# A change to a kernel

A Trainium2 kernel in Tile for eight cores. Each change is traced through the code before it is run; then its result is given, and at the end why.

## The inputs

From the reference program:

~~~python
D_MODEL = 1024
BATCH = 1
SEQ = 1024
DEPTH = 2
CHUNK = 64
N_META = 16
EPS = 1e-6
GLA_HEADS = 4
GLA_DV = D_MODEL // 2 // GLA_HEADS
GLA_DK = GLA_DV // 2
GLA_LOWRANK = 16
GLA_TAU = 16.0
FOX_DH = 64
FOX_HEADS = D_MODEL // 2 // FOX_DH
Q_BLOCK = 128
FORGET_BIAS_INIT = 4.0
D_FF = 128 * (-(-8 * D_MODEL // (3 * 128)))
CONV_W = 3
GLA_WIDTH = GLA_HEADS * GLA_DV
FOX_WIDTH = FOX_HEADS * FOX_DH
MIX_WIDTH = GLA_WIDTH + FOX_WIDTH
IN_SIZES = (GLA_HEADS * GLA_DK, GLA_HEADS * GLA_DK, GLA_WIDTH, GLA_WIDTH, GLA_LOWRANK,
            FOX_WIDTH, FOX_WIDTH, FOX_WIDTH, FOX_HEADS)
N_IN = sum(IN_SIZES)
kernel_name = "hymba_style_gla_fox_convffn_streaming"
_drawn_inputs = setup_float32
def setup_float32(seed: int = 0) -> dict:
    key = jax.random.key(0)
    ks = jax.random.split(key, 16)
    def nrm(k, shape, scale):
        return jax.random.normal(k, shape, jnp.float32) * scale
    return {
        'x': nrm(ks[0], (BATCH, SEQ, D_MODEL), 1.0),
        'meta_tokens': nrm(ks[1], (N_META, D_MODEL), 1.0),
        'attn_norm': 1.0 + nrm(ks[2], (DEPTH, D_MODEL), 0.02),
        'w_in': nrm(ks[3], (DEPTH, D_MODEL, N_IN), D_MODEL ** -0.5),
        'w_alpha_up': nrm(ks[4], (DEPTH, GLA_LOWRANK, GLA_HEADS * GLA_DK), GLA_LOWRANK ** -0.5),
        'b_alpha': nrm(ks[5], (DEPTH, GLA_HEADS * GLA_DK), 0.1),
        'b_forget': FORGET_BIAS_INIT + nrm(ks[6], (DEPTH, FOX_HEADS), 0.5),
        'gla_norm': 1.0 + nrm(ks[7], (DEPTH, GLA_WIDTH), 0.02),
        'fox_norm': 1.0 + nrm(ks[8], (DEPTH, FOX_WIDTH), 0.02),
        'w_out': nrm(ks[9], (DEPTH, MIX_WIDTH, D_MODEL), MIX_WIDTH ** -0.5),
        'ffn_norm': 1.0 + nrm(ks[10], (DEPTH, D_MODEL), 0.02),
        'w_up': nrm(ks[11], (DEPTH, D_MODEL, 2 * D_FF), D_MODEL ** -0.5),
        'conv_w': nrm(ks[12], (DEPTH, CONV_W, 2 * D_FF), CONV_W ** -0.5),
        'conv_b': nrm(ks[13], (DEPTH, 2 * D_FF), 0.02),
        'w_down': nrm(ks[14], (DEPTH, D_FF, D_MODEL), D_FF ** -0.5),
        'final_norm': 1.0 + nrm(ks[15], (D_MODEL,), 0.02),
    }
def setup_float32(seed=0):
    import zlib
    import numpy as np
    out = dict(_drawn_inputs(seed))
    spreads = {}
    factors = {'gla_norm': 5.837,
     'fox_norm': 3.224,
     'ffn_norm': 3.241,
     'conv_b': 3.03,
     'final_norm': 2.872}
    for name, (base, spread) in spreads.items():
        noise = np.random.default_rng([zlib.crc32(name.encode()), seed]).standard_normal(out[name].shape)
        drawn = base * np.exp(spread * noise) if base else spread * noise
        out[name] = __import__('jax').numpy.asarray(drawn.astype(out[name].dtype))
    for name, factor in factors.items():
        out[name] = (out[name] * factor).astype(out[name].dtype)
    return out
def setup_inputs():
    return {k: jnp.asarray(v).astype(jnp.bfloat16) for k, v in setup_float32(0).items()}
~~~

## The kernel

This version passes the check below. Parts that the changes do not touch are left out, as marked.

~~~python
import numpy as np
import ml_dtypes
import concourse.bass as bass
import concourse.tile as tile
from concourse import mybir
F32 = mybir.dt.float32
BF = mybir.dt.bfloat16
ACT = mybir.ActivationFunctionType
ALU = mybir.AluOpType
AX = mybir.AxisListType
D = 1024
FF = 2816
EPS = 1e-6
NEG = -1e30
META, HALO, OWN, T = 0, 16, 20, 148
GQ, GK, GV, GR, GL, FQ, FK, FV, FG = 0, 256, 512, 1024, 1536, 1552, 2064, 2576, 3088
# ... lines 17 to 54 left out
def kernel(tc, ins, outs):
    nc = tc.nc
    V, S, P, PE = nc.vector, nc.scalar, nc.gpsimd, nc.tensor
# ... lines 58 to 68 left out
    with ExitStack() as es:
        cst = es.enter_context(tc.sbuf_pool(name="cst", bufs=1))
        wp = es.enter_context(tc.sbuf_pool(name="wp", bufs=RING))
        rot = es.enter_context(tc.sbuf_pool(name="rot", bufs=3))
        ps = es.enter_context(tc.psum_pool(name="ps", bufs=5))
        pacc = es.enter_context(tc.psum_pool(name="pacc", bufs=1))
        def pt(shape, dt=F32):
            return ps.tile(shape, dt, tag="ps", name="ps")
# ... lines 77 to 79 left out
        cb = cst.tile([128, 1152], BF, name="cb")
# ... lines 81 to 108 left out
        ident = cb[:, 0:128]
        o1024 = cb[:, 128:256]
        triu = cb[:, 256:384]
        mqk = cb[:, 384:512]
        mkq = cb[:, 512:640]
        o128 = cb[:, 640:768]
        wnorm = cb[:, 768:896]
        sel = cb[:, 896:1024]
        m0, m1 = c32[:, 0:1], c32[:, 1:2]
        mlt = c32[:, 2:10]
        keep = c32[:, 16:312]
        keep8 = c32[:, 312:328]
        h = cst.tile([128, 8, T], F32, name="h")
        xn = cst.tile([128, 8, T], BF, name="xn")
        va = cst.tile([128, 9, 128], BF, name="va")
        pm = cst.tile([128, 528], BF, name="pm")
        mt = cst.tile([128, 8, 9], F32, name="mt")
        nmm = cst.tile([128, 1], BF, name="nmm")
        zt = cst.tile([128, 312], F32, name="zt")
        yg = cst.tile([128, 4, T], BF, name="yg")
        ee = cst.tile([128, 2, T], F32, name="ee")
        epsb = cst.tile([128, 1], F32, name="epsb")
        s1 = cst.tile([67, 8, 3, T], BF, name="s1")
        s2 = cst.tile([64, 8, T], BF, name="s2")
        ytok = cst.tile([128, 1024], BF, name="ytok")
# ... lines 134 to 139 stand in the diff
        vrows(nc.gpsimd, 1, 0, vec2("ffn_norm"), 16)
        vrows(nc.gpsimd, 1, 16, vec2("conv_b"), 88)
        vrows(nc.gpsimd, 1, 104, ins["final_norm"].rearrange("(b p) -> b p", p=128), 8)
        cw = ins["conv_w"].rearrange("i j (b p) -> (i j b) p", p=128)
        vrows(nc.gpsimd, 2, 0, cw[0:128, :], 128)
        vrows(nc.gpsimd, 3, 0, cw[128:256, :], 128)
        vrows(nc.gpsimd, 0, 28, cw[256:264, :], 8)
        nc.gpsimd.dma_start(out=fg[:], in_=ins["fox_norm"].rearrange("i p -> p i"))
        nc.gpsimd.dma_start(out=wsm[:, 8:16, 0:16], in_=ins["w_in"][1, :, GL:GL + 16].rearrange("(k p) c -> p k c", p=128))
        nc.gpsimd.dma_start(out=wsm[:, 8:16, 16:24], in_=ins["w_in"][1, :, FG:FG + 8].rearrange("(k p) c -> p k c", p=128))
        def columns(parts):
            p = pt([128, 404], BF)
            for j, a, z, c in parts:
                PE.transpose(p[:, c:c + z - a], rows[j][a:z, :], cb[a:z, a:z])
# ... lines 154 to 166 left out
        bufs = []
        for i in range(2):
            b = K()
            b.flat = cst.tile([128, 4096], BF, tag=f"r1_{i}", name="r1")
            b.r1 = b.flat[0:67, 0:24 * T].rearrange("p (r t c) -> p r t c", r=8, t=3)
            b.g = cst.tile([128, 8, 130], F32, tag=f"g_{i}", name="g")
            b.r2 = cst.tile([128, 8, T], BF, tag=f"r2_{i}", name="r2")
# ... lines 174 to 180 left out
        sq0 = rot.tile([128, 8, T], BF, tag="sq", name="sq", bufs=1)
        for a in (0, 4):
            S.activation(out=sq0[:, a:a + 4, OWN:T], in_=px[:, a:a + 4], func=ACT.Square)
        V.tensor_copy(out=h[:, :, META:HALO], in_=pm20[:, :, 0:16])
        V.tensor_scalar(out=h[:, :, HALO:OWN], in0=pm20[:, :, 16:20], scalar1=m1, scalar2=None, op0=ALU.mult)
        V.scalar_tensor_tensor(out=h[:, :, HALO:OWN], in0=h[:, :, HALO - 4:HALO], scalar=m0,
                               in1=h[:, :, HALO:OWN], op0=ALU.mult, op1=ALU.add)
        V.tensor_tensor(out=sq0[:, :, 0:OWN], in0=h[:, :, 0:OWN], in1=h[:, :, 0:OWN], op=ALU.mult)
# ... lines 189 to 191 left out
        def rms(gain, c0=0, c1=T, sq=None):
            n = c1 - c0
            pv = pt([128, T])
            if sq is None:
                sq = rot.tile([128, 8, T], BF, tag="sq", name="sq", bufs=1)
# ... lines 197 to 207 left out
        def queued(d):
            if len(loads) >= 3:
                after(d, loads[-3], "loads in flight")
            if holds:
                after(d, holds.pop(), "the exchange first")
            loads.append(d)
        def wload_in(i, name, c0):
            t = ring()
            w = t[:].rearrange("p (k c) -> p k c", k=8)
            d = nc.sync.dma_start(out=w, in_=ins[name][i, :, c0:c0 + 256].rearrange("(k p) c -> p k c", p=128))
            queued(d)
            return w
# ... lines 220 to 224 left out
        def proj(w, bi):
            p = pt([128, T])
            for k in range(8):
                PE.matmul(p[:], w[:, k, bi * 128:(bi + 1) * 128], xn[:, k, :], start=k == 0, stop=k == 7)
            return p
        def layer(i, cc):
            v, b = vec[i], bufs[i]
            last = i == 1
            rms(v.attn, sq=sq0 if i == 0 else None)
# ... lines 234 to 242 stand in the diff
                PE.matmul(pf[:, 0:8], xn[:, k, OWN:T], v.wsm[:, k, 16:24], start=k == 0, stop=k == 7)
            for k in range(8):
                PE.matmul(pf[:, 8:16], xn[:, k, 0:128], v.wsm[:, k, 16:24], start=k == 0, stop=k == 7)
            pl = pt([128, T])
            for k in range(8):
                PE.matmul(pl[0:16, :], v.wsm[:, k, 0:16], xn[:, k, :], start=k == 0, stop=k == 7)
            glr = rot.tile([16, T], BF, tag="glr", name="glr", bufs=1)
            S.activation(out=glr[:], in_=pl[0:16, :], func=ACT.Copy)
            if i == 0:
                V.memset(zt[:, 2 * T:], 0.0)
            V.tensor_tensor(out=zt[:, 2 * T:2 * T + 8], in0=pf[:, 0:8], in1=v.bfo, op=ALU.add)
            V.tensor_tensor(out=zt[:, 2 * T + 8:2 * T + 16], in0=pf[:, 8:16], in1=v.bfo, op=ALU.add)
            ez = rot.tile([128, 312], F32, tag="ez", name="ez", bufs=1)
            ls = rot.tile([128, 312], F32, tag="ls", name="ls", bufs=1)
            nlf = rot.tile([128, 16], BF, tag="nlf", name="nlf", bufs=1)
            bc = rot.tile([128, 2, T], F32, tag="bc", name="bc", bufs=1)
            ex = rot.tile([128, 2, T], F32, tag="ex", name="ex", bufs=1)
            dec = rot.tile([128, 2, 2], F32, tag="dec", name="dec", bufs=1)
            bend = bc[:, :, OWN:T].rearrange("p a (c t) -> p a c t", c=2)[:, :, :, 63]
            def logsig(c0, c1):
                S.activation(out=ez[:, c0:c1], in_=zt[:, c0:c1], func=ACT.Abs)
                act(out=ez[:, c0:c1], in_=ez[:, c0:c1], func=ACT.Exp, scale=-1.0)
                act(out=ez[:, c0:c1], in_=ez[:, c0:c1], func=ACT.Ln, bias=1.0)
                V.scalar_tensor_tensor(out=ls[:, c0:c1], in0=zt[:, c0:c1], scalar=0.0, in1=ez[:, c0:c1], op0=ALU.min, op1=ALU.subtract)
# ... lines 267 to 269 left out
            def alpha():
# ... lines 271 to 273 left out
                for bb in range(2):
                    V.tensor_scalar(out=zt[:, bb * T:(bb + 1) * T], in0=pa[:, bb, :], scalar1=v.ba[:, bb:bb + 1], scalar2=None, op0=ALU.add)
            def crows(src, tri, n, c1, e0, nh):
                pc = pt([128, nh, n])
                for e in range(nh):
                    PE.matmul(pc[:, e, :], src[:, e0 + e:e0 + e + 1].to_broadcast([128, 128]), tri, start=True, stop=True)
                hi = rot.tile([67, 512], BF, tag="chi", name="chi", bufs=2)
                hv = hi[64:67, 0:nh * n].rearrange("p (a b) -> p a b", a=nh)
                S.activation(out=hv, in_=pc[64:67, :, :], func=ACT.Identity, scale=c32[64:67, 10:11], bias=c32[64:67, 11:12])
                V.scalar_tensor_tensor(out=s1[64:67, e0:e0 + nh, 1, c1:c1 + n], in0=pc[64:67, :, :], scalar=c32[64:67, 12:13],
                                       in1=hv, op0=ALU.mult, op1=ALU.add)
            def decays():
                V.tensor_tensor_scan(out=bc[:].rearrange("p a b -> p (a b)"), data0=keep, data1=ls[:, 0:2 * T], initial=0.0,
                                     op0=ALU.mult, op1=ALU.add)
                if i == 0:
                    V.memset(ee[:, :, HALO:OWN], 0.0)
                for bb in range(2):
                    ch = bc[:, bb, OWN:T].rearrange("p (c t) -> p c t", c=2)
                    V.tensor_tensor(out=ee[:, bb, OWN:T].rearrange("p (c t) -> p c t", c=2),
                                    in0=ch[:, :, 63:64].to_broadcast([128, 2, 64]), in1=ch, op=ALU.subtract)
                V.tensor_tensor(out=ee[:, :, 0:16], in0=bc[:, :, 15:16].to_broadcast([128, 2, 16]), in1=bc[:, :, 0:16], op=ALU.subtract)
                act(out=ex[:], in_=ee[:], func=ACT.Exp, scale=1.0 / 16)
# ... lines 296 to 302 stand in the diff
                    for bi in range(2):
                        p = proj(ws[half], bi)
                        for e in range(2):
                            d = half * 4 + bi * 2 + e
                            sc = 0.125 if t == 0 else 1.0
                            dst, src = s1[0:64, d, t, :], p[e * 64:(e + 1) * 64, :]
                            if e == 0:
                                S.activation(out=dst, in_=src, func=ACT.Copy, scale=sc)
                            else:
                                V.tensor_scalar(out=dst, in0=src, scalar1=sc, scalar2=None, op0=ALU.mult)
                        steps.get(ne, lambda: None)()
                        ne += 1
            inc = cc.remote_dma_broadcast_einops(b.r1, s1[:], remote_sem=cc.sems[i * 3], rearrange="R p S t c -> S p R t c")
# ... lines 316 to 324 stand in the diff
                V.tensor_tensor(out=kp[:, bb, :], in0=p[:], in1=ex[:, bb, :], op=ALU.mult)
            gv = rot.tile([128, 4, T], BF, tag="gv", name="gv", bufs=1)
            for half in range(2):
# ... lines 328 to 395 stand in the diff
                    PE.matmul(pmt[:, q, :], r1[:, q, 0, OWN:T], km, start=True, stop=True)
                PE.matmul(pmt[:, 8, :], r1[:, 0, 0, 0:128], km, start=True, stop=False)
                PE.matmul(pmt[:, 8, :], ident, mqk[:, 0:16], start=False, stop=True)
                V.tensor_reduce(out=mt[:, :, 8:9], in_=pmt[:, 0:8, :], axis=AX.X, op=ALU.max)
                V.tensor_reduce(out=nmm[0:16, :], in_=pmt[0:16, 8, :], axis=AX.X, op=ALU.max, negate=True)
            def rowmax(q):
                lq = r1[:, q, 0, OWN:T]
                for j0 in range(0, q + 1, 4):
                    j1 = min(j0 + 4, q + 1)
                    p = pt([128, 4, 128])
                    jd = j1 - 1 if j1 == q + 1 else j1
                    if jd > j0:
                        PE.matmul(p[:, 0:jd - j0, :], lq, r1[:, j0:jd, 1, OWN:T], start=True, stop=True)
                    if jd < j1:
                        PE.matmul(p[:, jd - j0, :], lq, r1[:, q, 1, OWN:T], start=True, stop=False)
                        PE.matmul(p[:, jd - j0, :], ident, mqk, start=False, stop=True)
                    V.tensor_reduce(out=mt[:, q, j0:j1].unsqueeze(2), in_=p[:, 0:j1 - j0, :], axis=AX.X, op=ALU.max)
            def groupmax(g):
                q0, q1 = GRP[g]
                nq = q1 - q0
                V.tensor_tensor(out=mt[:, q0:q1, 0:8], in0=mt[:, q0:q1, 0:8],
                                in1=offs[:, 0:8].unsqueeze(1).to_broadcast([128, nq, 8]), op=ALU.add)
                nms[g] = rot.tile([128, 4], BF, tag="nm", name="nm", bufs=2)
                V.tensor_reduce(out=nms[g][:, 0:nq].unsqueeze(2), in_=mt[:, q0:q1, :], axis=AX.X, op=ALU.max, negate=True)
            def maxrows(g):
                q0, q1 = GRP[g]
# ... lines 422 to 450 stand in the diff
                        PE.matmul(p[:, a, :], ident, mkq, start=False, stop=True)
# ... lines 452 to 477 stand in the diff
            pvt = pt([128, 9, 64], BF)
# ... lines 479 to 582 stand in the diff
            def accs():
                return [pacc.tile([128, 512], F32, tag=f"acc{a}", name="acc")[:, 0:3 * T].rearrange("p (a b) -> p a b", a=3) for a in range(3)]
            def residual(acc):
                for a in range(3):
                    k1 = min(3, 8 - a * 3)
                    V.tensor_tensor(out=h[:, a * 3:a * 3 + k1, c0:c1], in0=h[:, a * 3:a * 3 + k1, c0:c1],
                                    in1=acc[a][:, 0:k1, 0:n], op=ALU.add)
            acc = accs()
            for kb in (0, 2, 1, 3):
                for ob in range(8):
                    PE.matmul(acc[ob // 3][:, ob % 3, 0:n], wo[kb // 2][:, kb % 2, ob * 128:(ob + 1) * 128], yg[:, kb, c0:c1],
                              start=kb == 0 and ob % 3 == 0, stop=False)
            V.tensor_copy(out=b.r2[64:128, 0::2, :], in_=b.r2[0:64, 1::2, :])
            for kb in range(4):
                for ob in range(8):
                    PE.matmul(acc[ob // 3][:, ob % 3, 0:n], wo[2 + kb // 2][:, kb % 2, ob * 128:(ob + 1) * 128], b.r2[:, kb * 2, c0:c1],
                              start=False, stop=kb == 3 and ob in (2, 5, 7))
            residual(acc)
            rms(v.ffn, c0, c1)
            S.preload_act_table_set(SILU)
            acc = accs()
            pend = []
            def down(kb, wd, bi, a_t):
# ... lines 606 to 611 stand in the diff
                wd = wload_rows(i, "w_down", c * 256)
                for bi in range(2):
                    kb = c * 2 + bi
                    p = pt([128, 2, T])
                    for z, w in enumerate((wu, wg)):
                        for k in range(8):
# ... lines 618 to 638 stand in the diff
            residual(acc)
        shared = [x for b in bufs for x in (b.flat[:], b.g[:], b.r2[:])]
        with tc.collective(replica_groups=[list(range(8))], shared_outs=shared, sems=8) as cc:
            for i in range(2):
                layer(i, cc)
            rms(vec[0].fin, OWN, T)
            halves = []
            for z in range(2):
                py = pt([128, 4, 128], BF)
                for k in range(4):
                    PE.transpose(py[:, k, :], xn[:, z * 4 + k, OWN:T], ident)
                yv = ytok[:, z * 512:(z + 1) * 512]
                src = py[:].rearrange("p k c -> p (k c)")
                if z == 0:
                    V.tensor_copy(out=yv, in_=src)
                else:
                    S.activation(out=yv, in_=src, func=ACT.Copy)
                dst = bufs[z].flat[:].rearrange("p (r c) -> p r c", r=8)
                inc = cc.remote_dma_broadcast_einops(dst, yv, remote_sem=cc.sems[6 + z], repeat="R p c -> S p R c")
                cc.wait_inc(cc.sems[6 + z], inc, acquire=[dst])
                halves.append(dst)
        for z in range(2):
            nc.sync.dma_start(out=out[0][:, z * 512:(z + 1) * 512].rearrange("(r p) c -> p r c", p=128), in_=halves[z])
~~~

## The check

Each version is built for the chip and then run in the instruction-level simulator with its race detector on. The run must end, and the outputs must be finite and agree with the reference within bounds. A version can fail by a data race, a semaphore race, a deadlock, NaN or inf, wrong values, a read of memory that it has not written, or a refusal by the build. The simulator fills memory that was never written with NaN and refuses most reads of bytes that still belong to an earlier tile. Tile gives a tile its slot at its first write; tiles of one tag take their slots in the order in which the code first writes them, while other ready work may be reordered; a deadlock over slots is found when the kernel is built.

## Change 1, to the kernel above

~~~diff
--- before.py
+++ after.py
@@ -134,6 +134,8 @@
         V.memset(epsb[:], EPS)
         V.memset(s1[64:67, :, :, :].rearrange("p r t c -> p (r t c)").bitcast(F32), 0.0)
         V.memset(nmm[:], 0.0)
+        minus = cst.tile([128, 4], F32, name="minus")
+        V.memset(minus[:], -1.0)
         V.memset(pm[:], 0.0)
         dummy = cst.tile([1, 2], F32, name="dummy")
         P.tensor_scalar(out=s1[64:67, :, 0, :], in0=s1[64:67, :, 0, :], scalar1=0.0, scalar2=c32[64:67, 13:14], op0=ALU.mult, op1=ALU.add)
@@ -234,9 +236,9 @@
             wk, wq_, wv_ = ([wload_in(i, "w_in", c0 + half * 256) for half in range(2)] for c0 in (FK, FQ, FV))
             wgk = wload_in(i, "w_in", GK)
             wgv = [wload_in(i, "w_in", GV)]
+            wgv.append(wload_in(i, "w_in", GV + 256))
+            wgq = wload_in(i, "w_in", GQ)
             if i == 1:
-                wgv.append(wload_in(i, "w_in", GV + 256))
-                wgq = wload_in(i, "w_in", GQ)
                 wr = [wload_in(i, "w_in", GR + half * 256) for half in range(2)]
             pf = pt([128, 16])
             for k in range(8):
@@ -296,7 +298,7 @@
                 act(out=dec[:], in_=bend, func=ACT.Exp, scale=1.0 / 16)
             steps = {0: forget, 1: alpha, 3: lambda: crows(nlf[:, 0:8], triu, 128, OWN, 0, 4),
                      4: lambda: crows(nlf[:, 0:8], triu, 128, OWN, 4, 4), 5: lambda: crows(nlf[:, 8:16], triu[:, 0:16], 16, 0, 0, 8),
-                     6: lambda: logsig(0, 2 * T), 9: decays}
+                     8: lambda: logsig(0, 2 * T)}
             ne = 0
             for t, ws in ((1, wk), (0, wq_), (2, wv_)):
                 for half in range(2):
@@ -316,9 +318,8 @@
             cc.wait_inc(cc.sems[i * 3], inc, acquire=[b.r1])
             holds.append(P.memset(dummy[:, i:i + 1], 0.0))
             if i == 0:
-                wgv.append(wload_in(i, "w_in", GV + 256))
-                wgq = wload_in(i, "w_in", GQ)
                 wr = [wload_in(i, "w_in", GR + half * 256) for half in range(2)]
+            decays()
             kp = rot.tile([128, 2, T], BF, tag="kp", name="kp", bufs=1)
             for bb in range(2):
                 p = proj(wgk, bb)
@@ -328,68 +329,60 @@
                 for bi in range(2):
                     p = proj(wgv[half], bi)
                     S.activation(out=gv[:, half * 2 + bi, :], in_=p[:], func=ACT.Copy)
-            pk = pt([128, 6, 128], BF)
-            pkm = pt([128, 6, 128], BF)
-            for j in range(6):
-                src = kp[:, j, :] if j < 2 else gv[:, j - 2, :]
-                PE.transpose(pk[:, j, :], src[:, OWN:T], ident)
-                PE.transpose(pkm[:, j, :], src[:, 0:128], ident)
             kv = rot.tile([128, 6, 128], BF, tag="kv", name="kv", bufs=1)
             kvm = rot.tile([16, 6, 128], BF, tag="kvm", name="kvm", bufs=1)
-            V.tensor_copy(out=kv[:], in_=pk[:])
-            S.activation(out=kvm[:], in_=pkm[0:16], func=ACT.Copy)
             gq = rot.tile([128, 2, T], BF, tag="gq", name="gq", bufs=1)
-            sg = rot.tile([128, 4, T], BF, tag="sg", name="sg", bufs=1)
-            ers = {}
+            sg = rot.tile([128, 4, T], F32, tag="sg", name="sg", bufs=1)
+            gc = rot.tile([128, 4, T], F32, tag="gc", name="gc", bufs=1)
+            u = rot.tile([128, 3, 2, 128], F32, tag="u", name="u", bufs=1)
+            def turn_kv():
+                pk = pt([128, 6, 128], BF)
+                pkm = pt([128, 6, 128], BF)
+                for j in range(6):
+                    src = kp[:, j, :] if j < 2 else gv[:, j - 2, :]
+                    PE.transpose(pk[:, j, :], src[:, OWN:T], ident)
+                for j in range(6):
+                    src = kp[:, j, :] if j < 2 else gv[:, j - 2, :]
+                    PE.transpose(pkm[:, j, :], src[:, 0:128], ident)
+                return pk, pkm
             def gq_block(bb):
                 p = proj(wgq, bb)
                 S.activation(out=gq[:, bb, :], in_=p[:], func=ACT.Copy, scale=0.125)
             def gr_block(hd):
                 p = proj(wr[hd // 2], hd % 2)
-                er = rot.tile([128, T], F32, tag="er", name="er", bufs=4)
-                gc = rot.tile([128, T], BF, tag="gc", name="gc", bufs=4)
-                act(out=er[:], in_=p[:], func=ACT.Exp, scale=-1.0)
-                S.activation(out=gc[:], in_=p[:], func=ACT.Copy, scale=v.gla[:, hd:hd + 1])
-                ers[hd] = er, gc
-            def gr_done(hd):
-                er, gc = ers[hd]
-                V.tensor_scalar(out=er[:], in0=er[:], scalar1=1.0, scalar2=None, op0=ALU.add)
-                V.reciprocal(out=er[:], in_=er[:])
-                V.tensor_tensor(out=sg[:, hd, :], in0=gc[:], in1=er[:], op=ALU.mult)
-            gq_block(0)
-            pu = [pt([128, 2, 128]) for _ in range(3)]
-            for j in range(3):
-                for hd in range(4):
-                    bb, q = hd // 2, (hd % 2) * 64
-                    src = kvm[0:16] if j == 2 else kv[j * 64:(j + 1) * 64]
-                    PE.matmul(pu[j][q:q + 64, bb, :], src[:, bb, q:q + 64], src[:, 2 + hd, :], start=True, stop=True)
-            u = [rot.tile([128, 2, 128], F32, tag=f"u{j}", name="u", bufs=1) for j in range(3)]
-            for j in range(3):
-                S.activation(out=u[j][:], in_=pu[j][:], func=ACT.Copy)
-            gs = rot.tile([128, 130], F32, tag="gs", name="gs", bufs=2)
-            for bb in range(2):
-                V.scalar_tensor_tensor(out=gs[:, bb * 64:(bb + 1) * 64].bitcast(BF), in0=pu[0][:, bb, :], scalar=dec[:, bb, 1:2],
-                                       in1=u[1][:, bb, :], op0=ALU.mult, op1=ALU.add)
-            V.tensor_tensor(out=gs[:, 128:130], in0=bend[:, :, 0], in1=bend[:, :, 1], op=ALU.add)
-            inc = cc.remote_dma_broadcast_einops(b.g[:], gs[:], remote_sem=cc.sems[i * 3 + 1], repeat="R p c -> S p R c")
-            cc.wait_inc(cc.sems[i * 3 + 1], inc, acquire=[b.g[:]])
-            gq_block(1)
+                V.tensor_copy(out=gc[:, hd, :], in_=p[:])
+            def updates():
+                pu = pt([128, 4, 128]), pt([128, 2, 128])
+                for j in range(3):
+                    for hd in range(4):
+                        bb, q = hd // 2, (hd % 2) * 64
+                        src = kvm[0:16] if j == 2 else kv[j * 64:(j + 1) * 64]
+                        dst = pu[1][q:q + 64, bb, :] if j == 2 else pu[0][q:q + 64, j * 2 + bb, :]
+                        PE.matmul(dst, src[:, bb, q:q + 64], src[:, 2 + hd, :], start=True, stop=True)
+                S.activation(out=u[:, 0:2].rearrange("p a b c -> p (a b) c"), in_=pu[0][:], func=ACT.Copy)
+                S.activation(out=u[:, 2], in_=pu[1][:], func=ACT.Copy)
+                gs = rot.tile([128, 130], F32, tag="gs", name="gs", bufs=2)
+                for bb in range(2):
+                    V.scalar_tensor_tensor(out=gs[:, bb * 64:(bb + 1) * 64].bitcast(BF), in0=u[:, 0, bb, :], scalar=dec[:, bb, 1:2],
+                                           in1=u[:, 1, bb, :], op0=ALU.mult, op1=ALU.add)
+                V.tensor_tensor(out=gs[:, 128:130], in0=bend[:, :, 0], in1=bend[:, :, 1], op=ALU.add)
+                inc = cc.remote_dma_broadcast_einops(b.g[:], gs[:], remote_sem=cc.sems[i * 3 + 1], repeat="R p c -> S p R c")
+                cc.wait_inc(cc.sems[i * 3 + 1], inc, acquire=[b.g[:]])
             if i == 0:
-                V.memset(va[:], 1.0)
                 V.memset(mt[:], NEG)
-            if i == 0:
                 V.tensor_copy(out=fgf[:], in_=fg[:])
             r1 = b.r1
-            po = pt([128, 9])
-            PE.matmul(po[:, 0:1], sel[0:67, :], r1[:, 0, 1, 15:16], start=True, stop=True)
-            PE.matmul(po[:, 1:9], sel[0:67, :], r1[:, :, 1, T - 1], start=True, stop=True)
+            km = r1[:, 0, 1, 0:16]
+            GRP = ((0, 3), (3, 6), (6, 8))
             tot = rot.tile([128, 9], F32, tag="tot", name="tot", bufs=1)
             offs = rot.tile([128, 9], F32, tag="offs", name="offs", bufs=1)
-            V.tensor_copy(out=tot[:], in_=po[:])
-            V.tensor_tensor_scan(out=offs[:], data0=tot[:], data1=tot[:], initial=0.0, op0=ALU.add, op1=ALU.bypass)
-            km = r1[:, 0, 1, 0:16]
-            GRP = ((0, 4), (4, 8))
             nms = {}
+            def offsets():
+                po = pt([128, 9])
+                PE.matmul(po[:, 0:1], sel[0:67, :], r1[:, 0, 1, 15:16], start=True, stop=True)
+                PE.matmul(po[:, 1:9], sel[0:67, :], r1[:, :, 1, T - 1], start=True, stop=True)
+                V.tensor_copy(out=tot[:], in_=po[:])
+                V.tensor_tensor_scan(out=offs[:], data0=tot[:], data1=tot[:], initial=0.0, op0=ALU.add, op1=ALU.bypass)
             def metamax():
                 pmt = pt([128, 9, 16])
                 for q in range(8):
@@ -422,29 +415,23 @@
                 pr = pt([128, 4, 128])
                 for q in range(q1 - q0):
                     PE.matmul(pr[:, q, :], nms[g][:, q:q + 1].to_broadcast([128, 128]), ident, start=True, stop=True)
-                S.activation(out=r1[64:65, q0:q1, 0, OWN:T], in_=pr[64:65], func=ACT.Copy)
-            def fnorm(pv, n, dst):
-                sq = rot.tile([128, 512], BF, tag="fsq", name="fsq", bufs=2)
-                S.activation(out=sq[:, 0:n], in_=pv[:, 0:n], func=ACT.Square)
-                pn = pt([128, 512])
-                PE.matmul(pn[:, 0:n], wnorm, sq[:, 0:n], start=True, stop=True)
-                fr = rot.tile([64, 512], F32, tag="fr", name="fr", bufs=2)
-                act(out=fr[:, 0:n], in_=pn[0:64, 0:n], func=ACT.Ln)
-                act(out=fr[:, 0:n], in_=fr[:, 0:n], func=ACT.Exp, scale=-0.5)
-                src, f = pv[0:64, 0:n], fr[:, 0:n]
-                if n > 128:
-                    src, f = (x.rearrange("p (a b) -> p a b", b=128) for x in (src, f))
-                V.scalar_tensor_tensor(out=dst, in0=src, scalar=v.fox, in1=f, op0=ALU.mult, op1=ALU.mult)
+                if g == 0:
+                    PE.matmul(pr[:, 3, 0:16], nmm[:, 0:1].to_broadcast([128, 128]), cb[:, 0:16], start=True, stop=True)
+                S.activation(out=r1[64:65, q0:q1, 0, OWN:T], in_=pr[64:65, 0:q1 - q0], func=ACT.Copy)
+                if g == 0:
+                    S.activation(out=r1[64:65, 0, 0, 0:16], in_=pr[64:65, 3, 0:16], func=ACT.Copy)
             def attend(g, pv):
                 q0, q1 = GRP[g]
                 nq = q1 - q0
+                n = nq * 128
                 todo = []
                 def pv_step():
                     lhs, a, rhs, j = todo.pop(0)
-                    PE.matmul(pv[:, a * 128:], lhs, rhs, start=j < 0, stop=j == q1 - 1)
+                    PE.matmul(pv[:, a * 128:n], lhs, rhs, start=j < 0, stop=j == q1 - 1)
                 for j in range(-1, q1):
                     a = max(0, j - q0)
                     p = pt([128, 4, 128])
+                    pf_ = p[:].rearrange("p a b -> p (a b)")
                     lk = r1[:, 0, 1, 0:128] if j < 0 else r1[:, j, 1, OWN:T]
                     if j >= q0:
                         PE.matmul(p[:, a, :], lk, r1[:, j, 0, OWN:T], start=True, stop=False)
@@ -452,26 +439,123 @@
                         if a + 1 < nq:
                             PE.matmul(p[:, a + 1:nq, :], lk, r1[:, j + 1:q1, 0, OWN:T], start=True, stop=True)
                     else:
-                        PE.matmul(p[:], lk, r1[:, q0:q1, 0, OWN:T], start=True, stop=True)
+                        PE.matmul(p[:, 0:nq], lk, r1[:, q0:q1, 0, OWN:T], start=True, stop=True)
                     if j < 0:
-                        e = pm[:, 0:512]
-                        act(out=e[0:16, :], in_=p[0:16].rearrange("p a b -> p (a b)"), func=ACT.Exp)
-                        todo.append((va[:, 8, :], 0, e, j))
+                        m = n
+                        if g == 0:
+                            m = n + 16
+                            PE.matmul(p[:, 3, 0:16], lk, r1[:, 0, 0, 0:16], start=True, stop=False)
+                            PE.matmul(p[:, 3, 0:16], ident, mkq[:, 0:16], start=False, stop=True)
+                        act(out=pm[0:16, 0:m], in_=pf_[0:16, 0:m], func=ACT.Exp)
+                        if g == 0:
+                            PE.matmul(pv[:, n:m], va[:, 8, :], pm[:, n:m], start=True, stop=True)
+                        todo.append((va[:, 8, :], 0, pm[:, 0:n], j))
                     else:
-                        e = rot.tile([128, 512], BF, tag="pe", name="pe", bufs=4)
-                        act(out=e[:, a * 128:], in_=p[:, a:].rearrange("p a b -> p (a b)"), func=ACT.Exp, bias=offs[:, j:j + 1])
-                        todo.append((va[:, j, :], a, e[:, a * 128:], j))
+                        e = rot.tile([128, 384], BF, tag="pe", name="pe", bufs=4)
+                        act(out=e[:, a * 128:n], in_=pf_[:, a * 128:n], func=ACT.Exp, bias=offs[:, j:j + 1])
+                        todo.append((va[:, j, :], a, e[:, a * 128:n], j))
                     if len(todo) > 2:
                         pv_step()
                     yield
                 while todo:
                     pv_step()
                 yield
-            def halo_cols(q0, q1):
-                V.tensor_copy(out=s2[:, q0 + 1:q1 + 1, HALO:OWN], in_=s2[:, q0:q1, T - 4:T])
             def vacc(a):
                 return pacc.tile([128, 512], F32, tag=f"acc{a}", name="acc")
-            for q in range(4):
+            sqs, frs = {}, {}
+            def fsquare(g, pv, n):
+                sqs[g] = rot.tile([128, 400], BF, tag="fsq", name="fsq", bufs=2)
+                if g == 2:
+                    S.activation(out=sqs[g][:, 0:n], in_=pv[:, 0:n], func=ACT.Square)
+                else:
+                    tmp = rot.tile([128, 400], BF, tag="ftm", name="ftm", bufs=1)
+                    V.tensor_copy(out=tmp[:, 0:n], in_=pv[:, 0:n])
+                    V.tensor_tensor(out=sqs[g][:, 0:n], in0=tmp[:, 0:n], in1=tmp[:, 0:n], op=ALU.mult)
+            def frstd(g, n):
+                pn = pt([128, 512])
+                PE.matmul(pn[:, 0:n], wnorm, sqs[g][:, 0:n], start=True, stop=True)
+                frs[g] = rot.tile([64, 400], F32, tag="fr", name="fr", bufs=2)
+                act(out=frs[g][:, 0:n], in_=pn[0:64, 0:n], func=ACT.Ln)
+                act(out=frs[g][:, 0:n], in_=frs[g][:, 0:n], func=ACT.Exp, scale=-0.5)
+            def fscale(g, pv):
+                q0, q1 = GRP[g]
+                n = (q1 - q0) * 128
+                V.scalar_tensor_tensor(out=s2[:, q0:q1, OWN:T], in0=pv[0:64, 0:n].rearrange("p (a b) -> p a b", b=128), scalar=v.fox,
+                                       in1=frs[g][:, 0:n].rearrange("p (a b) -> p a b", b=128), op0=ALU.mult, op1=ALU.mult)
+                q1 = min(q1, 7)
+                V.tensor_copy(out=s2[:, q0 + 1:q1 + 1, HALO:OWN], in_=s2[:, q0:q1, T - 4:T])
+                if g == 0:
+                    V.scalar_tensor_tensor(out=s2[:, 0, 0:16], in0=pv[0:64, n:n + 16], scalar=v.fox, in1=frs[g][:, n:n + 16],
+                                           op0=ALU.mult, op1=ALU.mult)
+                    V.tensor_copy(out=s2[:, 1:8, 0:16], in_=s2[:, 0:1, 0:16].to_broadcast([64, 7, 16]))
+                    V.tensor_copy(out=s2[:, 0, HALO:OWN], in_=s2[:, 0, HALO - 4:HALO])
+            su = rot.tile([128, 9, 2, 128], BF, tag="su", name="su", bufs=1)
+            wl = rot.tile([128, 2, 9], F32, tag="wl", name="wl", bufs=1)
+            G = b.g
+            def prefix_weights():
+                ld = G[:, :, 128:130].rearrange("p s b -> p b s")
+                lm = rot.tile([128, 2, 8], F32, tag="lm", name="lm", bufs=1)
+                V.tensor_tensor(out=lm[:], in0=ld, in1=mlt.unsqueeze(1).to_broadcast([128, 2, 8]), op=ALU.mult)
+                cs = rot.tile([128, 2, 8], F32, tag="cs", name="cs", bufs=1)
+                V.tensor_tensor_scan(out=cs[:].rearrange("p a b -> p (a b)"), data0=keep8, data1=lm[:].rearrange("p a b -> p (a b)"),
+                                     initial=0.0, op0=ALU.mult, op1=ALU.add)
+                V.tensor_tensor(out=wl[:, :, 0:8], in0=cs[:, :, 7:8].to_broadcast([128, 2, 8]), in1=cs[:], op=ALU.subtract)
+                V.tensor_copy(out=wl[:, :, 8:9], in_=cs[:, :, 7:8])
+                act(out=wl[:], in_=wl[:], func=ACT.Exp, scale=1.0 / 16)
+            def prefix_terms():
+                V.tensor_tensor(out=wl[:, :, 0:8], in0=wl[:, :, 0:8], in1=mlt.unsqueeze(1).to_broadcast([128, 2, 8]), op=ALU.mult)
+                V.tensor_tensor(out=su[:, 0:8], in0=G[:, :, 0:128].bitcast(BF).rearrange("p s (b v) -> p s b v", b=2),
+                                in1=wl[:, :, 0:8].rearrange("p b s -> p s b").unsqueeze(3).to_broadcast([128, 8, 2, 128]), op=ALU.mult)
+                V.tensor_tensor(out=su[:, 8], in0=u[:, 2], in1=wl[:, :, 8:9].to_broadcast([128, 2, 128]), op=ALU.mult)
+            st = [rot.tile([128, 2, 128], BF, tag=f"st{j}", name="st", bufs=1) for j in range(4)]
+            def states():
+                p0 = pt([128, 2, 128])
+                for s in range(9):
+                    PE.matmul(p0[:].rearrange("p a b -> p (a b)"), ident, su[:, s].rearrange("p a b -> p (a b)"), start=s == 0, stop=s == 8)
+                V.tensor_copy(out=st[0][:], in_=p0[:])
+                V.tensor_copy(out=st[3][:], in_=u[:, 2])
+                for bb in range(2):
+                    V.scalar_tensor_tensor(out=st[1][:, bb, :], in0=p0[:, bb, :], scalar=dec[:, bb, 0:1], in1=u[:, 0, bb, :],
+                                           op0=ALU.mult, op1=ALU.add)
+                for bb in range(2):
+                    V.scalar_tensor_tensor(out=st[2][:, bb, :], in0=st[1][:, bb, :], scalar=dec[:, bb, 1:2], in1=u[:, 1, bb, :],
+                                           op0=ALU.mult, op1=ALU.add)
+            obs = []
+            def outputs():
+                for par in range(2):
+                    q = par * 64
+                    po = pt([128, 2, T])
+                    for bb in range(2):
+                        for j, (a, z) in ((0, (16, 20)), (1, (20, 84)), (2, (84, 148)), (3, (0, 16))):
+                            PE.matmul(po[:, bb, a:z], st[j][q:q + 64, bb, :], gq[q:q + 64, bb, a:z], start=True, stop=True)
+                    ob = rot.tile([128, 2, T], BF, tag="gob", name="gob", bufs=2)
+                    V.tensor_copy(out=ob[:], in_=po[:])
+                    sq = rot.tile([128, 2, T], BF, tag="gsq", name="gsq", bufs=2)
+                    V.tensor_tensor(out=sq[:], in0=ob[:], in1=ob[:], op=ALU.mult)
+                    obs.append((ob, sq))
+            def out_norms():
+                pns = []
+                for ob, sq in obs:
+                    pn = pt([128, 2, T])
+                    PE.matmul(pn[:].rearrange("p a b -> p (a b)"), o128, sq[:].rearrange("p a b -> p (a b)"), start=True, stop=True)
+                    pns.append(pn)
+                for par in range(2):
+                    gr = rot.tile([128, 2, T], F32, tag="grs", name="grs", bufs=2)
+                    act(out=gr[:], in_=pns[par][:], func=ACT.Ln, bias=epsb[:, 0:1])
+                    act(out=gr[:], in_=gr[:], func=ACT.Exp, scale=-0.5)
+                    for bb in range(2):
+                        hd = bb * 2 + par
+                        V.scalar_tensor_tensor(out=gr[:, bb, :], in0=obs[par][0][:, bb, :], scalar=v.gla[:, hd:hd + 1], in1=gr[:, bb, :],
+                                               op0=ALU.mult, op1=ALU.mult)
+                    V.tensor_tensor(out=yg[:, par::2, :], in0=gr[:], in1=sg[:, par::2, :], op=ALU.mult)
+            def gates():
+                act(out=sg[:], in_=gc[:], func=ACT.Exp, scale=-1.0)
+                P.tensor_scalar(out=sg[:], in0=sg[:], scalar1=1.0, scalar2=None, op0=ALU.add)
+                P.tensor_tensor(out=sg[:], in0=sg[:], in1=minus[:].unsqueeze(2).to_broadcast([128, 4, T]), op=ALU.pow)
+                P.tensor_tensor(out=sg[:], in0=gc[:], in1=sg[:], op=ALU.mult)
+            pv0, pv1, pv2 = vacc(0), vacc(1), vacc(2)
+            offsets()
+            for q in range(3):
                 rowmax(q)
             metamax()
             groupmax(0)
@@ -479,104 +563,77 @@
             for r in range(8):
                 PE.transpose(pvt[:, r, :], r1[0:64, r, 2, OWN:T], cb[0:64, 0:64])
             PE.transpose(pvt[:, 8, :], r1[0:64, 0, 2, 0:128], cb[0:64, 0:64])
+            if i == 0:
+                V.memset(va[:, :, 64:128], 1.0)
+                V.memset(va[:, 8, 0:64], 0.0)
             S.activation(out=va[:, 0:8, 0:64], in_=pvt[:, 0:8, :], func=ACT.Copy)
             S.activation(out=va[0:16, 8, 0:64], in_=pvt[0:16, 8, :], func=ACT.Copy)
+            rowmax(3)
+            maxrows(0)
+            pk, pkm = turn_kv()
+            S.activation(out=kvm[:], in_=pkm[0:16], func=ACT.Copy)
+            a0 = attend(0, pv0)
+            next(a0)
+            rowmax(4)
+            next(a0)
+            V.tensor_copy(out=kv[:], in_=pk[:])
+            next(a0)
+            rowmax(5)
+            next(a0)
+            groupmax(1)
+            updates()
+            next(a0)
+            gq_block(0)
+            gq_block(1)
+            maxrows(1)
+            fsquare(0, pv0, 400)
+            a1 = attend(1, pv1)
+            next(a1)
+            rowmax(6)
+            next(a1)
+            next(a1)
+            rowmax(7)
+            next(a1)
+            frstd(0, 400)
+            next(a1)
+            groupmax(2)
+            next(a1)
+            next(a1)
             gr_block(0)
-            maxrows(0)
-            pv0, pv1, pvm = vacc(0), vacc(1), vacc(2)
-            st0 = attend(0, pv0)
-            for q in range(4, 8):
-                rowmax(q)
-                next(st0)
-            groupmax(1)
-            for _ in st0:
-                pass
+            maxrows(2)
+            next(a1)
+            fscale(0, pv0)
+            a2 = attend(2, pv2)
+            next(a2)
             gr_block(1)
-            pr = pt([128, 16])
-            PE.matmul(pr[:], nmm[:, 0:1].to_broadcast([128, 128]), cb[:, 0:16], start=True, stop=True)
-            S.activation(out=r1[64:65, 0, 0, 0:16], in_=pr[64:65, :], func=ACT.Copy)
-            maxrows(1)
-            st1 = attend(1, pv1)
-            next(st1)
-            next(st1)
-            p = pt([128, 16])
-            PE.matmul(p[:], r1[:, 0, 1, 0:128], r1[:, 0, 0, 0:16], start=True, stop=False)
-            PE.matmul(p[:], ident, mkq[:, 0:16], start=False, stop=True)
-            act(out=pm[0:16, 512:528], in_=p[0:16, :], func=ACT.Exp)
-            fnorm(pv0, 512, s2[:, 0:4, OWN:T])
-            next(st1)
-            PE.matmul(pvm[:, 0:16], va[:, 8, :], pm[:, 512:528], start=True, stop=True)
-            halo_cols(0, 4)
-            G = b.g
-            ld = G[:, :, 128:130].rearrange("p s b -> p b s")
-            lm = rot.tile([128, 2, 8], F32, tag="lm", name="lm", bufs=1)
-            V.tensor_tensor(out=lm[:], in0=ld, in1=mlt.unsqueeze(1).to_broadcast([128, 2, 8]), op=ALU.mult)
-            cs = rot.tile([128, 2, 8], F32, tag="cs", name="cs", bufs=1)
-            V.tensor_tensor_scan(out=cs[:].rearrange("p a b -> p (a b)"), data0=keep8, data1=lm[:].rearrange("p a b -> p (a b)"),
-                                 initial=0.0, op0=ALU.mult, op1=ALU.add)
-            wl = rot.tile([128, 2, 9], F32, tag="wl", name="wl", bufs=1)
-            V.tensor_tensor(out=wl[:, :, 0:8], in0=cs[:, :, 7:8].to_broadcast([128, 2, 8]), in1=cs[:], op=ALU.subtract)
-            V.tensor_copy(out=wl[:, :, 8:9], in_=cs[:, :, 7:8])
-            act(out=wl[:], in_=wl[:], func=ACT.Exp, scale=1.0 / 16)
-            next(st1)
-            fnorm(pvm, 16, s2[:, 0, 0:16])
-            V.tensor_tensor(out=wl[:, :, 0:8], in0=wl[:, :, 0:8], in1=mlt.unsqueeze(1).to_broadcast([128, 2, 8]), op=ALU.mult)
-            su = rot.tile([128, 9, 2, 128], BF, tag="su", name="su", bufs=1)
-            V.tensor_tensor(out=su[:, 0:8], in0=G[:, :, 0:128].bitcast(BF).rearrange("p s (b v) -> p s b v", b=2),
-                            in1=wl[:, :, 0:8].rearrange("p b s -> p s b").unsqueeze(3).to_broadcast([128, 8, 2, 128]), op=ALU.mult)
-            V.tensor_tensor(out=su[:, 8], in0=u[2][:], in1=wl[:, :, 8:9].to_broadcast([128, 2, 128]), op=ALU.mult)
-            V.tensor_copy(out=s2[:, 1:8, 0:16], in_=s2[:, 0:1, 0:16].to_broadcast([64, 7, 16]))
-            V.tensor_copy(out=s2[:, 0, HALO:OWN], in_=s2[:, 0, HALO - 4:HALO])
-            next(st1)
+            next(a2)
+            fsquare(1, pv1, 384)
             gr_block(2)
-            for hd in range(3):
-                gr_done(hd)
-            next(st1)
-            next(st1)
-            p0 = pt([128, 2, 128])
-            for s in range(9):
-                PE.matmul(p0[:].rearrange("p a b -> p (a b)"), ident, su[:, s].rearrange("p a b -> p (a b)"), start=s == 0, stop=s == 8)
-            st = [rot.tile([128, 2, 128], BF, tag=f"st{j}", name="st", bufs=1) for j in range(4)]
-            V.tensor_copy(out=st[0][:], in_=p0[:])
-            V.tensor_copy(out=st[3][:], in_=u[2][:])
-            for bb in range(2):
-                V.scalar_tensor_tensor(out=st[1][:, bb, :], in0=p0[:, bb, :], scalar=dec[:, bb, 0:1], in1=u[0][:, bb, :],
-                                       op0=ALU.mult, op1=ALU.add)
-                V.scalar_tensor_tensor(out=st[2][:, bb, :], in0=st[1][:, bb, :], scalar=dec[:, bb, 1:2], in1=u[1][:, bb, :],
-                                       op0=ALU.mult, op1=ALU.add)
-            for _ in st1:
-                pass
+            next(a2)
+            prefix_weights()
             gr_block(3)
-            fnorm(pv1, 512, s2[:, 4:8, OWN:T])
-            halo_cols(4, 7)
-            inc = cc.remote_dma_broadcast_einops(b.r2[0:64], s2[:], remote_sem=cc.sems[i * 3 + 2], rearrange="R p S c -> S p R c")
-            cc.wait_inc(cc.sems[i * 3 + 2], inc, acquire=[b.r2[:]])
-            gr_done(3)
-            pos = []
-            for par in range(2):
-                q = par * 64
-                po = pt([128, 2, T])
-                for bb in range(2):
-                    for j, (a, z) in ((0, (16, 20)), (1, (20, 84)), (2, (84, 148)), (3, (0, 16))):
-                        PE.matmul(po[:, bb, a:z], st[j][q:q + 64, bb, :], gq[q:q + 64, bb, a:z], start=True, stop=True)
-                pos.append(po)
-            pns = []
-            for par in range(2):
-                sq = rot.tile([128, 2, T], BF, tag="gsq", name="gsq", bufs=2)
-                S.activation(out=sq[:], in_=pos[par][:], func=ACT.Square)
-                pn = pt([128, 2, T])
-                PE.matmul(pn[:].rearrange("p a b -> p (a b)"), o128, sq[:].rearrange("p a b -> p (a b)"), start=True, stop=True)
-                pns.append(pn)
-            for par in range(2):
-                gr = rot.tile([128, 2, T], F32, tag="grs", name="grs", bufs=2)
-                act(out=gr[:], in_=pns[par][:], func=ACT.Ln, bias=epsb[:, 0:1])
-                act(out=gr[:], in_=gr[:], func=ACT.Exp, scale=-0.5)
-                tt = rot.tile([128, 2, T], BF, tag="gtt", name="gtt", bufs=2)
-                V.tensor_tensor(out=tt[:], in0=pos[par][:], in1=gr[:], op=ALU.mult)
-                V.tensor_tensor(out=yg[:, par::2, :], in0=tt[:], in1=sg[:, par::2, :], op=ALU.mult)
+            next(a2)
+            gates()
+            prefix_terms()
+            frstd(1, 384)
+            next(a2)
             if i == 0:
                 columns([(1, 0, 112, 36), (2, 0, 128, 148), (3, 0, 128, 276)])
                 columns([(0, 0, 36, 0)])
+            next(a2)
+            fscale(1, pv1)
+            next(a2)
+            states()
+            next(a2)
+            next(a2)
+            next(a2)
+            fsquare(2, pv2, 256)
+            frstd(2, 256)
+            fscale(2, pv2)
+            inc = cc.remote_dma_broadcast_einops(b.r2[0:64], s2[:], remote_sem=cc.sems[i * 3 + 2], rearrange="R p S c -> S p R c")
+            cc.wait_inc(cc.sems[i * 3 + 2], inc, acquire=[b.r2[:]])
+            outputs()
+            out_norms()
             c0, c1 = (HALO + 2, T) if last else (0, T)
             n = c1 - c0
             wo = [wload_rows(i, "w_out", r * 256) for r in range(4)]
@@ -606,6 +663,13 @@
                 for ob in range(8):
                     PE.matmul(acc[ob // 3][:, ob % 3, 0:n], wd[:, bi, ob * 128:(ob + 1) * 128], a_t[:, 0:n],
                               start=kb == 0 and ob % 3 == 0, stop=kb == 21 and ob in (2, 5, 7))
+            conv = []
+            def glu(kb, wd, bi, ys):
+                gsl = rot.tile([128, T], F32, tag="gsl", name="gsl", bufs=2)
+                act(out=gsl[:, 0:n], in_=ys[1][:, 0:n], func=ACT.Silu)
+                at = rot.tile([128, T], BF, tag="at", name="at", bufs=5)
+                V.tensor_tensor(out=at[:, 0:n], in0=ys[0][:, 0:n], in1=gsl[:, 0:n], op=ALU.mult)
+                pend.append((kb, wd, bi, at))
             for c in range(11):
                 wu = wload_in(i, "w_up", c * 256)
                 wg = wload_in(i, "w_up", FF + c * 256)
@@ -618,21 +682,22 @@
                             PE.matmul(p[:, z, 0:n], w[:, k, bi * 128:(bi + 1) * 128], xn[:, k, c0:c1], start=k == 0, stop=k == 7)
                     if len(pend) >= 2:
                         down(*pend.pop(0))
-                    ys = []
-                    for z in range(2):
+                    ys = {}
+                    for z in (1, 0):
                         fb = z * 22 + kb
                         y = rot.tile([128, T], F32, tag=f"y{z}", name="y", bufs=3)
                         S.activation(out=y[:, 0:n], in_=p[:, z, 0:n], func=ACT.Identity, scale=v.cw(2, fb), bias=v.cb[:, fb:fb + 1])
+                        ys[z] = y
+                    for z in (1, 0):
+                        fb, y = z * 22 + kb, ys[z]
                         V.scalar_tensor_tensor(out=y[:, 1:n], in0=p[:, z, 0:n - 1], scalar=v.cw(1, fb), in1=y[:, 1:n],
                                                op0=ALU.mult, op1=ALU.add)
                         V.scalar_tensor_tensor(out=y[:, 2:n], in0=p[:, z, 0:n - 2], scalar=v.cw(0, fb), in1=y[:, 2:n],
                                                op0=ALU.mult, op1=ALU.add)
-                        ys.append(y)
-                    gsl = rot.tile([128, T], F32, tag="gsl", name="gsl", bufs=3)
-                    act(out=gsl[:, 0:n], in_=ys[1][:, 0:n], func=ACT.Silu)
-                    at = rot.tile([128, T], BF, tag="at", name="at", bufs=5)
-                    V.tensor_tensor(out=at[:, 0:n], in0=ys[0][:, 0:n], in1=gsl[:, 0:n], op=ALU.mult)
-                    pend.append((kb, wd, bi, at))
+                    conv.append((kb, wd, bi, ys))
+                    if len(conv) > 1:
+                        glu(*conv.pop(0))
+            glu(*conv.pop(0))
             S.preload_act_table_set(LNEXP)
             for a in pend:
                 down(*a)
~~~

### Trace

1. Diff in order:
   - `minus` [128,4] F32 in `cst`, memset by V.
   - Loads of `wgv[1]` and `wgq` move ahead, tag of `ring()`.
   - `steps`: alpha's logsig moves from 6 to 8, and `decays` moves to after the first exchange.
   - `pk`/`pkm`, gates, `updates` and `offsets` become functions; `sg`, `gc`, `u` become single F32 tiles.
   - `GRP` becomes 3/3/2 queries, and the meta queries share bank columns 384:400.
   - `fnorm` splits into `fsquare`/`frstd`/`fscale`; GLA prefix and outputs move.
   - `va` memsets narrow.
   - The FFN delays `glu` by one block; tags `y0`, `y1`, `gsl`, `at`.

2. Is `minus` written before use? `V.memset(minus[:], -1.0)` covers all four columns. `minus[:].unsqueeze(2).to_broadcast([128, 4, T])` matches `sg` [128,4,148]. Initialised.

3. Can the earlier loads wait forever? Layer 0 now has 2+2+2+1+2+1 = 10 loads before the projections; layer 1 had 12 in this same order. PE uses them as loaded: wk, wq, wv, wgk, wgv, wgq, wr. Each early use frees a slot without needing a later load. The hold now falls on `wr[0]`; `P.memset(dummy...)` precedes it and needs only the first exchange, which reads `s1`. No cycle.

4. Does `decays` see its inputs? `alpha` runs at ne=1, `logsig(0, 2*T)` at ne=8 of 0..11, then `decays()`, then `kp` reads `ex`. `crows` at 3, 4 and 5 needs `forget` at 0. `dec` is read only in `updates`, `states`. Ordered.

5. Do the generators finish? Group 0 has j=-1..2, four yields plus the flush, 5 in all; `next(a0)` appears 5 times. Group 1 has j=-1..5, so 8; `next(a1)` is 8. Group 2 has j=-1..7, so 10; `next(a2)` is 10. No StopIteration, and every flush precedes its `fsquare`: `fsquare(0)` after the fifth, `fsquare(1)` after the eighth, `fsquare(2)` after the tenth.

6. Are row maxima complete for each group? `rowmax` 0,1,2 and `metamax` precede `groupmax(0)`; 3,4,5 precede `groupmax(1)`; 6,7 precede `groupmax(2)`. `mt` beyond j=q holds NEG. `metamax` reads all eight query blocks and meta queries before `maxrows(0)` alters row 64. Later `rowmax(4)` reads block 4 queries, whose row 64 changes only in `maxrows(1)`. `nms` has two slots for three groups; group 0's last reader is `maxrows(0)`, long before `groupmax(2)`. Sound.

7. Shared bank in `maxrows(0)`: `pr[:, 0..2]` hold the three queries and `pr[:, 3, 0:16]` the meta row, each a complete start/stop matmul. The Trainium skill (PSUM) says `first_mm` clears the bits, not data, so finished columns survive. `nmm` was zeroed in full and rows 0:16 rewritten.

8. Attend, g=0, j=-1: `p[:, 0:3]` is complete, then `p[:, 3, 0:16]` opens with start=True and adds the mask. Exp writes `pm[0:16, 0:400]`. `pv[:, 384:400]` starts and stops at once; only later does the `pv_step` with j=-1 open `pv[:, 0:384]` with start=True. Could that clear destroy an open sum? Columns 384:400 are closed, and every further step writes `a*128:384`. Last step: j=2, a=2, columns 256:384, stop=True. Rows 16:128 of `pm` are the initial zeros. For g=1, j=4: a=1, columns 128:384; `e` has exactly those written and only those are read. For g=2, n=256, j=7: a=1, columns 128:256.

9. `pm` reuse: a0's steps contain every read of `pm` before a1 writes it, and Tile orders the WAR. `pe` has four slots, with at most three entries in `todo`.

10. `va`: `[:, :, 64:128]` is 1, `[:, 8, 0:64]` is 0, then block 8 rows 0:16 and blocks 0:8 are copied. All bytes are written, so 0*NaN cannot arise.

11. Norm slices: `fsquare(0, pv0, 400)` and `frstd(0, 400)` cover the meta columns; `fscale` g=0 writes blocks 0:3, halos 1:4, meta and block 0's halo. g=1 writes blocks 3:6, halos 4:7; g=2 blocks 6:8, with q1=7, halo 7. All of `s2` is complete before its send. `fr` and `fsq` slot 0 are free by `frstd(2)`: `fscale(0)` and `frstd(0)` precede.

12. PSUM slots: ps 5 plus pacc 3 gives 8 banks. The longest holder is `pk`, released by `V.tensor_copy(out=kv[:]...)`, which needs only transposes; four other slots circulate meanwhile. `pu` uses [128,4,128] F32 = 2048 bytes, one bank. pv0..2 are read out before `accs()` reuses their tags.

13. State updates: index `j*2+bb` runs 0..3, and partitions 0:64 and 64:128 are both written, so `u[:, 0:2]` and `u[:, 2]` are full. `gs` = u0*dec1+u1, as before. `prefix_weights` reads `b.g` after the wait_inc inside `updates`. `states` uses `su` 0..8, all written by `prefix_terms`. `gq` and `kv` exist first.

14. Gates: the old form was p*gla*1/(1+exp(-p)). The new one is `gc`=p, `sg`=p*(1+exp(-p))^-1, with `v.gla[:, hd]`, hd=bb*2+par, applied in `out_norms`. `par::2` picks heads par and par+2, matching bb 0 and 1. All P operands are SBUF, as the GpSimd rule of the Trainium skill (PSUM) demands. The base is above 1, so no NaN. Is `ALU.pow` on GpSimd accepted? The Trainium skill does not say; no printed line contradicts it.

15. FFN: `ys` for kb and kb-1 coexist, two of three slots. `glu(kb-1)` follows kb's V ops, and the final `glu` drains kb=21. `down(kb)` moves from iteration kb+2 to kb+3; `at` has at most three pending of five. At chunk c+2, wd(c), wd(c+1), wu and wg must coexist, four ring slots; `RING` stands in a left-out line. The stop at kb==21 is still the last down.

16. Space: `er` and old `gc` lose 3552 bytes, `pe` 1024, `fr` 896, `fsq` 448, `gsl` 592; new `gc` 2368, `sg` 1184, `ftm` 800, `minus` 16. Net shrinkage, and `gob` equals the old `gtt`.

17. Weighing: no printed line shows a fault. The riskiest new access is the meta columns in pv0's bank, closed by the start/stop matmul finishing before the j=-1 step opens the group. The residual doubts are `pow` on GpSimd and the hidden ring depth. The forecast is that the version passes.

Verdict before the run: it passes the check (chance of passing: 84 in 100).

### Result

The version failed with a data race.

~~~text
concourse.bass_interp.WorkerRaceCondition: Worker process crashed during simulation: 1 (exit code 1), 2 (exit code 1), 3 (exit code 1), 4 (exit code 1), 5 (exit code 1), 6 (exit code 1), 7 (exit code 1), 8 (exit code 1)
Worker 1 raised bass_rust.PsumBankConflict: PSUM bank conflict (core 0): PE WRITE(ps_676) and the earlier PE WRITE(ps_676) both use PSUM bank 2, partitions 0-31, and nothing orders them: the earlier instruction is PE instruction #566 and engine PE is only synchronized with PE instructions through #544. PSUM collision: two Tensor Engine matmuls from different row tiles (stationary operands at SBUF partitions 0 and 64, tiling mode 64x64) write the same PSUM bank quadrant (partitions 0-63 and 0-63) without ordering. The PE array runs different row tiles of one tiling mode concurrently; on trn2 th [cut]
Prior Instruction I-680 :  PE Matmult out=[dt.float32@ps_676_set+128:[[512, 64], [1, 128]]] in=[dt.bfloat16@kv_537_set+512:[[768, 64], [1, 128]], dt.bfloat16@kv_537_set+128:[[768, 64], [1, 64]]] start_tensor_calc=True stop_tensor_calc=True tile_size=(64, 64) tile_position=(0, 0) ldweights=False  layer=timed_kernel
Current Instruction I-682 :  PE Matmult out=[dt.float32@ps_676_set+256:[[512, 64], [1, 128]]] in=[dt.bfloat16@kv_537_set+49408:[[768, 64], [1, 128]], dt.bfloat16@kv_537_set+49152:[[768, 64], [1, 64]]] start_tensor_calc=True stop_tensor_calc=True tile_size=(64, 64) tile_position=(64, 0) ldweights=False  layer=timed_kernel
Prior Instruction Traceback:
File "kernel.py", line 708, in kernel
layer(i, cc)
File "kernel.py", line 584, in layer
updates()
File "kernel.py", line 361, in updates
PE.matmul(dst, src[:, bb, q:q + 64], src[:, 2 + hd, :], start=True, stop=True)
~~~

## Trying a fix

The message names two TensorE writes of `ps_676`, bank 2; its hardware note is cut. Earlier I-680 writes at +128 from `kv` at +512 and +128: `j` = 0, `hd` = 2, `bb` = 1, rows from 0. Current I-682 writes at +256 from `kv` at +49408 = 64*768 + 256: `j` = 1, `hd` = 0, rows from 64. Change 1 put both `j` into one tile by `j * 2 + bb`, so the two row tiles write one bank, ordered only by the queue. The Trainium skill (PSUM) says different row tiles may not access one bank at once. Step 13 checked coverage only. Each `j` gets its own bank, as before change 1; `u` can stay one tile. `outputs` already takes a new `po` for each `par`, so no other printed place has this slip.

~~~diff
--- before.py
+++ after.py
@@ -353,13 +353,12 @@
                 V.tensor_copy(out=gc[:, hd, :], in_=p[:])
             def updates():
-                pu = pt([128, 4, 128]), pt([128, 2, 128])
+                pu = [pt([128, 2, 128]) for _ in range(3)]
                 for j in range(3):
                     for hd in range(4):
                         bb, q = hd // 2, (hd % 2) * 64
                         src = kvm[0:16] if j == 2 else kv[j * 64:(j + 1) * 64]
-                        dst = pu[1][q:q + 64, bb, :] if j == 2 else pu[0][q:q + 64, j * 2 + bb, :]
-                        PE.matmul(dst, src[:, bb, q:q + 64], src[:, 2 + hd, :], start=True, stop=True)
-                S.activation(out=u[:, 0:2].rearrange("p a b c -> p (a b) c"), in_=pu[0][:], func=ACT.Copy)
-                S.activation(out=u[:, 2], in_=pu[1][:], func=ACT.Copy)
+                        PE.matmul(pu[j][q:q + 64, bb, :], src[:, bb, q:q + 64], src[:, 2 + hd, :], start=True, stop=True)
+                for j in range(3):
+                    S.activation(out=u[:, j], in_=pu[j][:], func=ACT.Copy)
                 gs = rot.tile([128, 130], F32, tag="gs", name="gs", bufs=2)
                 for bb in range(2):
~~~

Each `pu[j]` now takes its own bank and is written from a single row tile, so no unordered pair remains; a later tile in that slot waits for the ScalarE copy. Three of the five `ps` slots are held instead of two, and `pk` and `pkm` have been read out by then, so no slot cycle arises. The three copies fill `u` as before. What could still show is `pow` on GpSimd, or the ring depth under the longer lag of `down`. Chance of passing: 85 in 100.

The patched version passed the check.

The run confirms that one bank for each `j` removes the reported conflict, and that `pow` on GpSimd and the ring depth do not fail the check; the patched version was not run on a chip. The patch cures the fault and adds no ordering between the two row tiles; its third `pu` tile may have to wait for a free `ps` slot. It gives up the merged `pu` tile and the single copy for `j` 0 and 1, while `u` stays one tile. No other printed place needs mending.

## Why change 1 failed

By the Trainium skill (PSUM), two TensorE writes from different row tiles of one tiling mode collide when they reach one bank quadrant at once, and software must keep them apart. Queue order and disjoint columns do not. Before the change, three separate `pu` tiles did.

A chip is harmed too. The skill reports error 1004 at four or more fp32 columns per matmul, and here there are 128. This kernel was not run on a chip.

The trace in hindsight. Step 13 missed the fault, though what it states of the indices and of coverage holds. It noted "index `j*2+bb` runs 0..3, and partitions 0:64 and 64:128 are both written" and concluded only that `u` is full. Step 12 had already counted `pu` as "2048 bytes, one bank". The unchecked assumption was that disjoint columns written by one engine in program order are safe. The line `src = kvm[0:16] if j == 2 else kv[j * 64:(j + 1) * 64]` shows stationary operands starting at partition 0 and at 64, and the removed `pu = [pt([128, 2, 128]) for _ in range(3)]` shows that one bank per `j` went away.

Step 17 falls with it: it called the meta columns the riskiest access and found no fault. Those columns use full-height operands (`va[:, 8, :]`), so they do not mix row tiles.

Step 5's counts of 5, 8 and 10 generator steps, step 15's delay of `down` from kb+2 to kb+3 and step 16's byte differences hold. The doubts about `pow` on GpSimd and the ring depth did not cause this failure: the patched version touches neither and passes.

To carry over. When a change merges matmul outputs into one PSUM tile, list for each matmul the start partition of its stationary operand beside its bank and output partitions. Different row tiles of one tiling mode must not write the same bank quadrant without ordering, even with disjoint columns; separate banks are one cure.
